# A change to a kernel

A Trainium2 kernel in raw Bass. Each change is traced through the code before it is run; then its result is given, and at the end why.

## The inputs

From the reference program:

~~~python
D_MODEL = 1024
BATCH = 1
SEQ = 512
DEPTH = 2
GLA_HEADS = 4
GLA_DK = 64
GLA_DV = 128
GLA_RANK = 16
GLA_TAU = 16.0
GLA_CHUNK = 64
DIFF_HEADS = 4
DIFF_DH = 64
DIFF_DV = 2 * DIFF_DH
Q_BLOCK = 128
A_QK = GLA_HEADS * GLA_DK
A_V = GLA_HEADS * GLA_DV
B_QK = DIFF_HEADS * 2 * DIFF_DH
B_V = DIFF_HEADS * DIFF_DV
EVEN_IN = 2 * A_QK + 2 * A_V + GLA_RANK + 2 * B_QK + B_V
EVEN_MIX = A_V + B_V
DIL_PATTERNS = ((128, 1), (512, 4), (2048, 16))
DIL_GROUPS = 3
DIL_HEADS = 4
DIL_DH = 128
ODD_IN = DIL_GROUPS * 3 * DIL_HEADS * DIL_DH
ODD_MIX = DIL_HEADS * DIL_DH
D_FF = 2816
CONV_W = 3
EPS = 1e-6
N_EVEN = (DEPTH + 1) // 2
N_ODD = DEPTH // 2
GRID_W = 64
CTX_LEN = 256
HEAD_DIM = 64
ATTN_WIDTH = D_MODEL // 2
N_Q_HEADS = ATTN_WIDTH // HEAD_DIM
N_KV_HEADS = 2
Q_GROUP = N_Q_HEADS // N_KV_HEADS
KV_WIDTH = N_KV_HEADS * HEAD_DIM
ATTN_SCALE = HEAD_DIM ** -0.5
ROPE_THETA = 10000.0
POOL_WINDOWS = (2, 4, 8, 16)
POOL_WIDTH = D_MODEL - ATTN_WIDTH
CHUNK = 128
N_MOD = 9
def setup_inputs(seed=0):
    out = dict(first_inputs(seed))
    for name, value in second_inputs(seed + 1).items():
        if name != "x":
            out[name + "_2"] = value
    return out
def setup_inputs(seed=0):
    import zlib
    import numpy as np
    out = dict(_drawn_inputs(seed))
    spreads = {}
    factors = {'norm_ffn': 2.999,
     'ev_b_a': 2.961,
     'ev_gla_gain': 6.311,
     'ev_dq_gain': 4.566,
     'ev_dk_gain': 4.969,
     'ev_lq1': 6.184,
     'ev_lk1': 8.0,
     'ev_diff_gain': 4.793,
     'od_q_gain': 8.0,
     'od_k_gain': 8.0,
     'ffn_conv_b': 6.192,
     'ctx_2': 8.0,
     'c_ctx_2': 4.253,
     'b_mod_2': 5.589,
     'norm_g_2': 3.245,
     'qk_norm_g_2': 8.0,
     'pool_scale_2': 8.0,
     'v_norm_g_2': 21.575,
     'b_sp_2': 31.081,
     'ev_lq2': 8.0,
     'ev_lk2': 8.0}
    for name, (base, spread) in spreads.items():
        noise = np.random.default_rng([zlib.crc32(name.encode()), seed]).standard_normal(out[name].shape)
        drawn = base * np.exp(spread * noise) if base else spread * noise
        out[name] = __import__('jax').numpy.asarray(drawn.astype(out[name].dtype))
    for name, factor in factors.items():
        out[name] = (out[name] * factor).astype(out[name].dtype)
    return out
~~~

## The kernel

This version passes the check below. Parts that the changes do not touch are left out, as marked.

~~~python
from contextlib import ExitStack
import numpy as np
import concourse.bass as bass
from concourse import mybir
F32 = mybir.dt.float32
F32R = mybir.dt.float32r
U32 = mybir.dt.uint32
ALU = mybir.AluOpType
ACT = mybir.ActivationFunctionType
AX_X = mybir.AxisListType.X
P = 128
D = 1024
DC = D // P
S = 512
TT = S // P
# ... lines 16 to 18 left out
SLAB = 2048
WPOOL = 512
# ... lines 21 to 27 left out
PLAN = {}
# ... lines 29 to 32 left out
    PLAN[_name] = (_n, _k)
# ... lines 34 to 39 left out
HALVED = {"cffn0": ("even_out", 0, "conv0"), "mix1": ("conv0", 30, "odd_in0"), "cffn1": ("odd_out", 0, "conv1"),
          "m01": ("ffn00", 30, "a_in"), "m02": ("a_out", 0, "ffn01"), "m10": ("ffn01", 30, "ffn10"),
          "m11": ("ffn10", 30, "c_in"), "m12": ("c_out", 0, "ffn11")}
EXTRA = {}
for _name, (_last, _i, _next) in HALVED.items():
    assert PLAN[_next][0] == PLAN[_last][0] + _i + 4
    for _j in range(2):
# ... lines 47 to 52 stand in the diff
    return row.rearrange("p (r n) -> p r n", r=4)[:, :, a // 4:(a + HS) // 4]
def by_class(norm, run):
    return run.rearrange("p (n r) -> p r n", r=4) if norm in IN_CLASSES else run
def class_blocks(norm, run):
# ... lines 57 to 72 left out
HALVED_AT = {NORM_ROUND[n]: HALVED[n][:2] for n in HALVED}
# ... lines 74 to 82 left out
SPLIT = {}
# ... lines 84 to 88 left out
    SPLIT[_name] = (_n, _k)
# ... lines 90 to 101 left out
KE_GLA, KE_SCAN, NEVEN = 0, 128, 640
# ... lines 103 to 113 left out
def build(nc, w_rank, stream, mod_stream, c_rows, params, xT, ctxT, keep, k_even, k_odd, k_a, w_a2, pool_w, w_spT, b_sp, out):
    def ts(i, n):
        return bass.ts(i, n)
    with ExitStack() as es:
# ... lines 118 to 128 left out
        h_hi = sb("h_hi", [P, DC, S], F32R)
        h_lo = sb("h_lo", [P, DC, S], F32R)
        raw = sb("raw", [P, 2, SLAB])
        whi = sb("whi", [P, 2, SLAB], F32R)
        wlo = sb("wlo", [P, 2, SLAB], F32R)
        stg_r, sq_r = scope([("stg_r", [P, 2, S], F32R), ("sq_r", [P, 2, S], F32R)])
        stg = sb("stg", [P, 2, S])
# ... lines 136 to 146 left out
        small = sb("small", [P, 64])
# ... lines 148 to 161 left out
        (aq, ak, sag, bq, bk, av, bv, arT, wa2, ke, gt, decay, attm, gb, kk, kkT, gst) = scope([
            ("aq", [P, 2, S]), ("ak", [P, 2, S]), ("sag", [P, 4, S]), ("bq", [P, 4, S]), ("bk", [P, 4, S]),
            ("av", [P, TT, S]), ("bv", [P, TT, S]), ("arT", [16, S]), ("wa2", [16, 256]), ("ke", [P, NEVEN]),
            ("gt", [P, 4, S]), ("decay", [P, 2, 8]), ("attm", [P, 2, S]), ("gb", [P, 2, S]), ("kk", [P, 2, S]),
            ("kkT", [P, 2, S]), ("gst", [P, 2, 7, P])])
        _, *dtmp = scope([("below", [P, 24 * S + S + 256 + NEVEN + 4 * S + 16 + 2 * S]),
                          ("dP", [P, 2, 2 * S]), ("dW", [P, 2, S]), ("dWT", [P, 2, S])])
        oq, okk, ov, ko, ko_r, oP, oW, oWT, oo = scope([
# ... lines 170 to 184 left out
        aux = bank[4:8]
# ... lines 186 to 191 left out
        stg_ready = sem("stg_ready")
        hi_done = sem("hi_done")
        lo_done = sem("lo_done")
# ... lines 195 to 229 left out
        sem_diff, sem_odd, sem_a = att_sems("diff"), att_sems("odd"), att_sems("rope")
        hn = hn_sems("hn")
        HN, PARTS = {}, {}
# ... lines 233 to 244 left out
        gla = {k: sem(f"gla_{k}") for k in ("la", "abs", "b", "eb", "kk", "turned", "copied", "kv", "state", "att",
                                            "masked", "out", "taken", "lastdiff")}
        lam_sem = {k: sem(f"lam_{k}") for k in ("prod", "sum", "exp")}
        rope = {k: sem(f"rope_{k}") for k in ("rot", "done")}
        poolm = {k: sem(f"poolm_{k}") for k in ("diff", "mixed")}
        cmix = {k: sem(f"cmix_{k}") for k in ("ss", "rs", "v", "mixed", "sv", "u")}
        DIFF_U = [(hd, t) for hd in range(4) for t in range(TT)]
        ODD_U = [(hh, r) for hh in range(2) for r in range(4)]
# ... lines 253 to 255 left out
        def x_ready(e, norm, c, first_half=False):
# ... lines 257 to 278 left out
        def projections_taken(e, name):
            n = ("even_in", "odd_in0", "odd_in1", "a_in2").index(name) + 1
            e.wait_ge(evac_act, n)
            e.wait_ge(evac_dve, n)
        block = es.enter_context(nc.Block())
        @block.sync
        def _(sp):
            for c in range(DC):
                sp.dma_start(x[:, c, :], xT[c * P:(c + 1) * P, :]).then_inc(x_loaded[c], 16)
            sp.dma_start(raw[:, 0, 0:NRANK], w_rank).then_inc(raw_loaded[0], 16)
            sp.dma_start(raw[:, 1, :], stream[0]).then_inc(raw_loaded[1], 16)
            def load(s, slot, at):
                sp.wait_ge(wlo_done, s - 1)
                sp.wait_ge(wlo_pool_done, s - 1)
                sp.dma_start(raw[:, slot, :], at).then_inc(raw_loaded[slot], 16)
# ... lines 294 to 300 left out
            first = slab_of("conv1", 8)
            loads(2, first)
            sp.wait_ge(stg_ready, SPLIT["conv1"][0] + 1)
# ... lines 304 to 310 left out
        def _(pe):
# ... lines 312 to 330 left out
            def unit_ready(norm, u):
                pe.wait_ge(hi_done, SPLIT[norm][0] + u + 1)
                pe.wait_ge(lo_done, SPLIT[norm][0] + u + 1)
            def stat(norm, k):
# ... lines 335 to 339 left out
                mm(aux[0][:, a:b], mean_of[D], ss[:, a:b], start=True, stop=True).then_inc(stat_done, 1)
            def first_pair(norm):
# ... lines 342 to 360 left out
                for kc in range(DC):
                    unit_ready(norm, kc)
                    for i in range(2):
                        half_out(n0 + i, kc, DC, (0, 1), h_hi, h_lo, 0, norm)
                    if norm in HALVED and kc == 4:
                        stat(norm, 1)
                for i in range(2):
                    for kc in range(DC):
                        if i == 0:
# ... lines 370 to 379 stand in the diff
                        last = half_out(s0 + i, kc, K, (0, 1), a_hi, a_lo, 0)
                    last.then_inc(half_done, 1)
                for i in (2, 3):
                    s = s0 + i
                    for j in range(2):
                        for kc in range(K):
                            w = slice(kc * 256 + j * P, kc * 256 + (j + 1) * P)
                            last = three(aux[i][:, j * HS:j * HS + HS], w_hi(s)[:, w], w_lo(s)[:, w],
                                         a_hi[:, kc, HS:], a_lo[:, kc, HS:], kc == 0, kc == K - 1)
                    last.then_inc(slab_done, 1)
                    if i == 2:
                        stat(norm, 0)
                first_pair(norm)
            def slab_out(s, slot, a_hi, a_lo, K, T, js=(0, 1), split0=None, after={}):
                slab_split(s)
                for kc in range(K):
                    if split0 is not None:
                        pe.wait_ge(hi_done, split0 + kc + 1)
                        pe.wait_ge(lo_done, split0 + kc + 1)
                    for j in js:
                        o = acc[slot][j][:, 0:T]
                        hi, lo = w_tile(whi, slot, kc, j), w_tile(wlo, slot, kc, j)
                        mm(o, hi, a_hi[:, kc, 0:T], start=(kc == 0), stop=False)
                        mm(o, hi, a_lo[:, kc, 0:T], start=False, stop=False)
                        last = mm(o, lo, a_hi[:, kc, 0:T], start=False, stop=(kc == K - 1))
                    if kc == K - 1:
                        last.then_inc(slab_done, 1)
                    if kc in after:
                        after[kc]()
            def slab_tokens(s, slot, tiles, col0=0, ncol=256, after={}):
                slab_split(s)
                for i, tok in enumerate(tiles):
                    o = acc[slot][i // 2][:, 256 * (i % 2):256 * (i % 2) + ncol]
                    for kc in range(DC):
                        w_h = whi[:, slot, kc * 256 + col0:kc * 256 + col0 + ncol]
                        w_l = wlo[:, slot, kc * 256 + col0:kc * 256 + col0 + ncol]
                        a_h, a_l = h_hi[:, kc, tok], h_lo[:, kc, tok]
                        mm(o, a_h, w_h, start=(kc == 0), stop=False)
                        mm(o, a_l, w_h, start=False, stop=False)
                        last = mm(o, a_h, w_l, start=False, stop=(kc == DC - 1))
                    if i == len(tiles) - 1:
                        last.then_inc(slab_done, 1)
                    if i in after:
                        after[i]()
# ... lines 424 to 448 left out
            def last_round(name, T, after=None):
                s = slab_of(name, 30)
                for i in range(4):
                    slab_out(s + i, (s + i) % 2, mid_hi[:, 0], mid_lo[:, 0], 6, T,
                             split0=SPLIT[name][0] + 16 if i == 0 else None)
# ... lines 454 to 457 left out
            def head_stats(name, tiles, width, T=S):
                for i in tiles:
                    n = HN[name][0] + i
                    o = aux[n % 2][:, 0:T]
                    if n not in PARTS:
                        pe.wait_ge(hn["sq"], n + 1)
                        mm(o, mean_of[width], sq[:, n % 2, 0:T], start=True, stop=True).then_inc(hn["stat"], 1)
                        continue
                    pe.wait_ge(hn["hi"], PARTS[n] + 1)
                    pe.wait_ge(hn["lo"], PARTS[n] + 1)
                    mm(o, mean_r[width][:], sq_hi(n, T), start=True, stop=False)
                    mm(o, mean_r[width][:], sq_lo(n, T), start=False, stop=True).then_inc(hn["stat"], 1)
            def attention(sems, n0, end, scores, nblocks, w_ap, mix):
                def score(n):
                    if n >= n0 + 2:
                        pe.wait_ge(sems["probs"], n - 1)
                    scores(n, acc[n % 2]).then_inc(sems["scores"], 1)
                def turn(n):
                    pe.wait_ge(sems["weights"], n + 1)
                    if n >= 1:
                        pe.wait_ge(sems["copied"], n)
                    for b in range(nblocks(n)):
                        last = nc.tensor.transpose(aux[b // 4][:, (b % 4) * P:(b % 4) * P + P],
                                                   w_ap[:, n % 2, b * P:(b + 1) * P], ident)
                    last.then_inc(sems["turned"], 1)
                def mixed(n):
                    pe.wait_ge(sems["copied"], n + 1)
                    mix(n).then_inc(sems["mixed"], 1)
                score(n0)
                score(n0 + 1)
                for n in range(n0, end):
                    if n + 2 < end:
                        score(n + 2)
                    turn(n)
                    if n > n0:
                        mixed(n - 1)
                mixed(end - 1)
# ... lines 495 to 501 left out
            mm(aux[2][:, 0:2], ones, small[:, 0:2], start=True, stop=True).then_inc(lam_sem["sum"], 1)
# ... lines 503 to 508 left out
            for p in range(2):
                mm(aux[2 + p][:], wa2[:, p * P:(p + 1) * P], arT[:], start=True, stop=True).then_inc(gla["la"], 1)
# ... lines 511 to 525 left out
            def gla_att(p):
# ... lines 527 to 529 left out
                else:
                    pe.wait_ge(gla["taken"], 2)
# ... lines 532 to 554 left out
            toks = [slice(t * P, (t + 1) * P) for t in range(TT)]
            for i in (3, 4):
                slab_tokens(s + i, (s + i) % 2, toks)
# ... lines 558 to 560 left out
                     8: {1: lambda: gla_att(0)}, 9: {1: lambda: gla_out(0)}, 10: {1: lambda: gla_att(1)}}
            for i in range(5, 11):
                slab_out(s + i, (s + i) % 2, h_hi, h_lo, DC, S, after=steps[i])
                if i >= 8:
# ... lines 565 to 571 stand in the diff
            pe.wait_ge(hn["out"], HN["qk"][0] + 8)
            def diff_scores(n, dst):
                hd, t = DIFF_U[n]
                for c in range(2):
                    mask(dst[c][:, t * P:(t + 1) * P], causal_r[:])
                for c in range(2):
                    last = onto_mask(dst[c][:, 0:(t + 1) * P], bq[64 * c:64 * c + 64, hd, t * P:(t + 1) * P],
                                     bk[64 * c:64 * c + 64, hd, 0:(t + 1) * P])
                return last
            def diff_mix(n):
                hd, t = DIFF_U[n]
                if t == 0 and hd >= 2:
                    pe.wait_ge(sem_diff["taken"], hd - 1)
                for b in range(t + 1):
                    last = mm(aux[2 + hd % 2][:, t * P:(t + 1) * P], bv[:, b, hd * P:(hd + 1) * P],
# ... lines 587 to 594 stand in the diff
                s = slab_of(f"odd_in{ps}")
                for i in range(6):
                    if ps or i >= 2:
                        slab_out(s + i, (s + i) % 2, h_hi, h_lo, DC, S)
                    if i:
                        head_stats(f"odd{ps}", [2 * i - 2, 2 * i - 1], 128)
                for g in range(3):
                    slab_tokens(s + 6 + g, (s + 6 + g) % 2, toks)
# ... lines 603 to 605 left out
                pe.wait_ge(hn["out"], HN[f"odd{ps}"][0] + 12)
                def odd_scores(n, dst):
                    hh, r = ODD_U[n % 8]
                    mask(dst[0], ko_r[:, KO_NEAR + r * S:KO_NEAR + (r + 1) * S])
                    mask(dst[1][:, 0:2 * P], ko_r[:, KO_G1:KO_G1 + 2 * P])
                    onto_mask(dst[0], oq[:, hh, r * P:(r + 1) * P], okk[:, hh, :])
                    for g in (1, 2):
                        last = onto_mask(dst[1][:, (g - 1) * P:g * P], oq[:, 2 * g + hh, r * P:(r + 1) * P],
                                         okk[:, 2 * g + hh, r * P:(r + 1) * P])
                    return last
# ... lines 616 to 622 stand in the diff
                        last = mm(o, v, oWT[:, n % 2, b * P:(b + 1) * P], start=(b == 0), stop=(b == 5))
                    return last
                pe.wait_ge(masks_ready, 5)
                attention(sem_odd, 8 * ps, 8 * ps + 8, odd_scores, lambda n: 6, oW, odd_mix)
            halved("cffn1", h_hi, h_lo, 4, SPLIT["odd"][0])
            ffn("conv1", S, lead=2)
            last_round("conv1", S, after="ctx0")
            ffn("ctx_ffn", CTX, split_h=SPLIT["ctx0"][0], middle="m00")
# ... lines 631 to 637 left out
            slot = (s + 2) % 2
# ... lines 639 to 653 left out
            def rotate(i):
                pe.wait_ge(hn["out"], HN["a"][0] + i + 1)
# ... lines 656 to 658 left out
                mm(aux[2 + i % 2][:], ka[:, KA_ROT:KA_ROT + P], src, start=True, stop=True).then_inc(rope["rot"], 1)
# ... lines 660 to 668 left out
            slot = s % 2
# ... lines 670 to 687 left out
            pe.wait_ge(hn["out"], HN["ctx"][0] + 1)
# ... lines 689 to 757 left out
            slab_out(s + 7, (s + 7) % 2, h_hi, h_lo, DC, S,
                     after={2: lambda: c_mixes(0, 4), 5: lambda: c_mix(4), 7: lambda: c_mixes(5, 8)})
# ... lines 760 to 763 left out
        def _(act):
# ... lines 765 to 814 left out
            def halved(norm, then=None):
                s0 = slab_of(*HALVED[norm][:2])
                for i in range(2):
                    split_next(s0 + i)
                    square(norm, 2 * i)
                    square(norm, 2 * i + 1)
                split_extra(s0 + 4)
                load_ln_exp()
                square(norm, 4)
                square(norm, 5)
                split_extra(s0 + 5)
                square(norm, 6)
                square(norm, 7)
                inverse(norm, 0)
                square(norm, 8)
                square(norm, 9)
                for u in range(4):
                    unit_hi(norm, u)
                square(norm, 10)
                square(norm, 11)
                for u in range(4, 8):
                    unit_hi(norm, u)
                inverse(norm, 1)
                for u in range(8, 16):
                    unit_hi(norm, u)
                    if u == 13 and then is not None:
                        A(small[:, 63:64], par[:, PC["eps"]:PC["eps"] + 1], then)
            hn_count = [0]
            def split_hi(n, dst, T=S):
                act.wait_ge(stg_ready, n + 1)
                A(dst, stg[:, n % 2, 0:T], ACT.Copy).then_inc(hi_done, 1)
            def head_square(n, src, T=S):
                if n >= 2:
                    act.wait_ge(hn["stat"], n - 1)
                A(sq[:, n % 2, 0:T], src, ACT.Square).then_inc(hn["sq"], 1)
                if n in PARTS:
                    act.wait_ge(hn["sq"], n + 1)
                    A(sq_hi(n, T), sq[:, n % 2, 0:T], ACT.Copy).then_inc(hn["hi"], 1)
            def head_inverse(n, T=S):
                act.wait_ge(hn["stat"], n + 1)
                if n >= 2:
                    act.wait_ge(hn["out"], n - 1)
                r = rstd[:, n % 2, 0:T]
                inv_rms(aux[n % 2][:, 0:T], r, r).then_inc(hn["rstd"], 1)
# ... lines 859 to 869 left out
            def head_norm(name, srcs, ready):
                n0 = HN[name][0]
                cnt = len(srcs)
                for i in range(cnt + 1):
                    if i < cnt:
                        ready(i)
                        head_square(n0 + i, srcs[i])
                    if i:
                        head_inverse(n0 + i - 1)
                hn_count[0] = n0 + cnt
# ... lines 880 to 951 left out
            def attention(sems, n0, end, width, ncomp, p_ap, wt_ap, after=None):
                def expo(n):
                    act.wait_ge(sems["negmax"], n + 1)
                    if n >= n0 + 2:
                        act.wait_ge(sems["weights"], n - 1)
                    b = n % 2
                    for c in range(ncomp):
                        w = width(n)
                        last = A(p_ap[:, b, c * S:c * S + w], flat[b][:, c * S:c * S + w], ACT.Exp,
                                 bias=small[:, SM_MAX + 2 * b + c:SM_MAX + 2 * b + c + 1],
                                 accum_out=small[:, SM_SUM + 4 * b + c:SM_SUM + 4 * b + c + 1])
                    last.then_inc(sems["probs"], 1)
                def copy(n):
                    act.wait_ge(sems["turned"], n + 1)
                    if n >= 2:
                        act.wait_ge(sems["mixed"], n - 1)
                    w = width(n)
                    A(wt_ap[:, n % 2, 0:w], flat[2][:, 0:w], ACT.Copy).then_inc(sems["copied"], 1)
                expo(n0)
                for n in range(n0, end):
                    if n + 1 < end:
                        expo(n + 1)
                    copy(n)
                    if after is not None:
                        after(n)
# ... lines 977 to 990 left out
            A(whi[:, 0, 0:NRANK], raw[:, 0, 0:NRANK], ACT.Copy).then_inc(whi_done, 1)
            act.wait_ge(raw_loaded[1], 16)
            A(whi[:, 1, :], raw[:, 1, :], ACT.Copy).then_inc(whi_done, 1)
# ... lines 994 to 1001 left out
            A(small[:, 2:4], aux[2][:, 0:2], ACT.Exp).then_inc(lam_sem["exp"], 1)
# ... lines 1003 to 1006 left out
            def gla_pair(p):
# ... lines 1008 to 1012 left out
                A(kk[:, p, :], gt[:, 1, :], ACT.Ln, bias=ones[:, 0:1]).then_inc(gla["abs"], 1)
# ... lines 1014 to 1019 left out
                A(gt[:, 3, :], gt[:, 2, :], ACT.Exp, scale=1.0 / 16).then_inc(gla["lastdiff"], 1)
# ... lines 1021 to 1032 left out
            for p in range(2):
                act.wait_ge(gla["turned"], p + 1)
                A(kkT[:, p, :], aux[2 + p][:], ACT.Copy).then_inc(gla["copied"], 1)
# ... lines 1036 to 1050 left out
            head_norm("gla", [gt[:, j, :] for j in range(4)], ready=lambda i: act.wait_ge(gla["taken"], i + 1))
            tokens_out(bv, 12, 1)
            projections_taken(act, "even_in")
            def diff_out(hd):
                act.wait_ge(sem_diff["mixed"], 4 * hd + 4)
                A(bq[:, hd, :], aux[2 + hd % 2][:], ACT.Copy).then_inc(sem_diff["taken"], 1)
            def diff_after(n):
                if n % 4 == 0 and n:
                    diff_out(n // 4 - 1)
                if n % 3 == 0 and 3 <= n <= 12:
                    j = n // 3 - 1
# ... lines 1062 to 1070 stand in the diff
            halved("mix1")
            act.wait_ge(slab_done, slab_of("odd_in0"))
            act.dma_start(ko[:], k_odd).then_inc(stage_loaded, 16)
            for ps in range(2):
                nm = f"odd_in{ps}"
                if ps:
                    act.wait_ge(sem_odd["mixed"], 8)
                for i in range(6):
                    qk, j = (oq, okk)[i % 2], 2 * (i // 2)
                    take(nm, i, qk[:, j, :])
                    head_step(f"odd{ps}", 2 * i, slab_of(nm, i), [qk[:, j, :], qk[:, j + 1, :]])
                for g in range(3):
                    s = slab_of(nm, 6 + g)
                    act.wait_ge(slab_done, s + 1)
                    ins = A(ov[:, g, 0:2, :], acc[s % 2][0][:].rearrange("p (t n) -> p t n", n=256), ACT.Copy)
                    if g == 2:
                        ins.then_inc(evac_act, 1)
                    split_next(s)
# ... lines 1089 to 1097 stand in the diff
                    square("ctx0", k)
                load_ln_exp()
            ffn("conv1", "conv", S, 1, early=ctx_squares)
            split_next(slab_of("conv1", 30))
# ... lines 1102 to 1133 left out
            for c in range(4):
                A(hc_hi[:, c, :], cx[:, c, :], ACT.Copy).then_inc(hc_hi_done, 1)
            take("a_in", 2, kall[:, CTX:])
            head_step("a", 4, slab_of("a_in", 2), [kall[:, CTX:]])
            for c in range(4, 8):
                A(hc_hi[:, c, :], cx[:, c, :], ACT.Copy).then_inc(hc_hi_done, 1)
# ... lines 1140 to 1148 left out
            def a_exp(n):
# ... lines 1150 to 1153 left out
                A(aP[:, b, :], flat[b][:, 0:768], ACT.Exp, bias=small[:, SM_MAX + b:SM_MAX + b + 1],
                  accum_out=small[:, SM_SUM + 4 * b:SM_SUM + 4 * b + 1]).then_inc(sem_a["probs"], 1)
            def a_copy(k):
# ... lines 1157 to 1160 left out
                A(aWT[:, n % 4, c:c + 384], aux[k % 3][:, 0:384], ACT.Copy).then_inc(sem_a["copied"], 1)
# ... lines 1162 to 1206 left out
            for t in range(2):
                A(vt[:, t, :], vt[:, t, :], ACT.Copy, scale=vss[:, 8 + t:9 + t]).then_inc(cmix["v"], 1)
# ... lines 1209 to 1211 left out
            def c_hi(j):
                act.wait_ge(stg_ready, SPLIT["c"][0] + j + 1)
                A(h_hi[:, j, :], u[:, j, :], ACT.Copy).then_inc(hi_done, 1)
# ... lines 1215 to 1226 left out
        def _(dve):
# ... lines 1228 to 1232 left out
                dve.wait_ge(dve_step, step[0])
            WD = SLAB - WPOOL
            def split_next(s, i2=0):
# ... lines 1236 to 1242 stand in the diff
                    dve.wait_ge(hi_done, n - 1)
                    dve.wait_ge(lo_done, n - 1)
            def split_extra(s):
                dve.wait_ge(whi_done, s + 1)
                V.tensor_tensor(w_lo(s)[:, 0:WD], raw[:, s % 2, 0:WD], w_hi(s)[:, 0:WD].bitcast(F32),
                                ALU.subtract).then_inc(wlo_done, 1)
# ... lines 1249 to 1254 left out
            def unit_y(norm, u):
# ... lines 1256 to 1260 left out
                if free > 0:
                    dve.wait_ge(hi_done, free)
                    dve.wait_ge(lo_done, free)
                V.scalar_tensor_tensor(out=class_blocks(norm, stgh[:, u % 4, :]),
                                       in0=by_class(norm, res[TOKENS[norm]][:, c, a:b]), scalar=norm_scale(norm, c),
                                       in1=by_class(norm, rstd[:, RSTD_SLOT[norm], a:b]), op0=ALU.mult, op1=ALU.mult)\
                    .then_inc(stg_ready, 1)
            def unit_lo(norm, u):
                c, a, b = UNITS[norm][u]
                dve.wait_ge(hi_done, SPLIT[norm][0] + u + 1)
                y, hi = class_blocks(norm, stgh[:, u % 4, :]), half_cols(norm, h_hi[:, c, :], a).bitcast(F32)
                dst, shift = half_cols(norm, h_lo[:, c, :], a), norm_shift(norm, c)
                if shift is None:
                    V.tensor_tensor(dst, y, hi, ALU.subtract).then_inc(lo_done, 1)
                else:
                    V.scalar_tensor_tensor(out=dst, in0=y, scalar=shift, in1=hi, op0=ALU.add, op1=ALU.subtract)\
                        .then_inc(lo_done, 1)
# ... lines 1278 to 1284 left out
            def residual_half(s, r, gate, first_half, order):
# ... lines 1286 to 1290 left out
                for j in range(2):
# ... lines 1292 to 1294 left out
                    ps = acc[s % 2][j][:, 0:HS] if first_half else aux[s - slab_of(*HALVED_AT[r])][:, j * HS:j * HS + HS]
# ... lines 1296 to 1302 left out
            def halved(norm, gate):
                r, s0 = NORM_ROUND[norm], slab_of(*HALVED[norm][:2])
                halves = 2 * list(HALVED).index(norm)
                for i in range(2):
                    residual((s0, i), r, S, gate)
                    if i:
                        add_square(norm, 2)
                    add_square(norm, 2 * i + 1)
                split_extra(s0 + 4)
                for i in (2, 3):
                    residual_half(s0 + i, r, gate, True, halves + i - 1)
                    add_square(norm, 2 * i)
                    add_square(norm, 2 * i + 1)
                split_extra(s0 + 5)
                residual_half(s0 + 2, r, gate, False, None)
                unit_y(norm, 0)
                unit_y(norm, 1)
                unit_lo(norm, 0)
                unit_y(norm, 2)
                unit_lo(norm, 1)
                add_square(norm, 8)
                add_square(norm, 9)
                unit_y(norm, 3)
                unit_lo(norm, 2)
                residual_half(s0 + 3, r, gate, False, None)
                unit_y(norm, 4)
                unit_lo(norm, 3)
                unit_y(norm, 5)
                unit_lo(norm, 4)
                add_square(norm, 10)
                add_square(norm, 11)
                for u in range(6, 16):
                    unit_y(norm, u)
                    unit_lo(norm, u - 1)
                unit_lo(norm, 15)
            def residual(s, r, T, gate):
                i = s[1]
                dve.wait_ge(slab_done, s[0] + i + 1)
                for j in range(2):
# ... lines 1342 to 1344 left out
                    ps, y = acc[(s[0] + i) % 2][j][:, 0:T], res[T]
# ... lines 1346 to 1449 left out
            def head_out(name, i, src, gain, dst, T=S):
                n = HN[name][0] + i
                dve.wait_ge(hn["rstd"], n + 1)
                V.scalar_tensor_tensor(out=dst, in0=src, scalar=gain, in1=rstd[:, n % 2, 0:T], op0=ALU.mult,
                                       op1=ALU.mult).then_inc(hn["out"], 1)
            def head_norm(name, srcs, gain):
                for i, src in enumerate(srcs):
                    if HN[name][0] + i in PARTS:
                        square_lo(name, i)
                        if i == 0:
                            continue
                        head_out(name, i - 1, srcs[i - 1], gain, srcs[i - 1])
                        if i == len(srcs) - 1:
                            head_out(name, i, src, gain, src)
                    else:
                        head_out(name, i, src, gain, src)
            def attention(sems, n0, end, ncomp, p_ap, w_ap, nblocks, after, last_slab):
# ... lines 1467 to 1545 left out
            def gla_pair(p):
# ... lines 1547 to 1556 left out
                V.tensor_tensor(gt[:, 2, :].rearrange("p (n c) -> p n c", c=64),
                                g3[:, :, 63:64].to_broadcast([P, 8, 64]), g3, ALU.subtract).then_inc(gla["b"], 1)
                dve.wait_ge(gla["lastdiff"], p + 1)
                V.tensor_tensor(kk[:, p, :], ak[:, p, :], gt[:, 3, :], ALU.mult).then_inc(gla["kk"], 1)
                V.scalar_tensor_tensor(out=aq[:, p, :], in0=aq[:, p, :], scalar=0.125, in1=gt[:, 0, :],
                                       op0=ALU.mult, op1=ALU.mult).then_inc(gla["eb"], 1)
                V.tensor_tensor(ak[:, p, :], ak[:, p, :], gt[:, 1, :], ALU.mult).then_inc(gla["eb"], 1)
# ... lines 1564 to 1595 left out
            def gla_take(hd):
                dve.wait_ge(gla["out"], hd + 1)
                V.tensor_copy(gt[:, hd, :], aux[2 + hd % 2][:]).then_inc(gla["taken"], 1)
# ... lines 1599 to 1635 left out
            dve.wait_ge(gla["taken"], 4)
            gg = PC["gla_gain"]
            head_norm("gla", [gt[:, j, :] for j in range(4)], par[:, gg:gg + 1])
            tokens_out(bv, 12, 1)
# ... lines 1640 to 1659 stand in the diff
            halved("mix1", None)
            for ps in range(2):
                nm = f"odd_in{ps}"
                if ps:
                    dve.wait_ge(sem_odd["mixed"], 8)
                def odd_out(i):
                    qk, j = (oq, okk)[i % 2], 2 * (i // 2)
                    gain = (small[:, 21:22], par[:, PC["odk"]:PC["odk"] + 1])[i % 2]
# ... lines 1668 to 1678 left out
                for g in range(3):
# ... lines 1680 to 1683 left out
                        ins.then_inc(evac_dve, 1)
                    else:
                        split_next(s)
# ... lines 1687 to 1705 stand in the diff
                for k in range(1, 8):
                    add_square("ctx0", k)
            def ctx_units(k):
# ... lines 1709 to 1785 left out
            def a_take(j):
# ... lines 1787 to 1789 left out
                V.tensor_copy(stg[:, (n0 + k) % 2, :], aux[3][:]).then_inc(stg_ready, 1)
            def pool_out(g):
# ... lines 1792 to 1794 left out
                V.tensor_scalar(stg[:, (n0 + 3 + g) % 2, :], acc[g // 2][g % 2][:], par[:, pc:pc + 1], None, ALU.mult)\
                    .then_inc(stg_ready, 1)
# ... lines 1797 to 1803 left out
            def a_weights(n):
# ... lines 1805 to 1811 left out
                V.tensor_scalar(aW[:, b, :], aP[:, b, :], small[:, 44:45], None, ALU.mult).then_inc(sem_a["weights"], 1)
# ... lines 1813 to 1844 left out
            def c_gate(g):
# ... lines 1846 to 1854 left out
                V.tensor_tensor(u[:, g, :], sv[:, g % 2, :], u[:, g, :], ALU.mult).then_inc(stg_ready, 1)
            def c_lo(j):
                dve.wait_ge(hi_done, n0 + j + 1)
                V.tensor_tensor(h_lo[:, j, :], u[:, j, :], h_hi[:, j, :].bitcast(F32), ALU.subtract).then_inc(lo_done, 1)
# ... lines 1859 to 1872 left out
        def _(pool):
            G = nc.gpsimd
            WD = SLAB - WPOOL
            step = [0]
            def link(ins):
# ... lines 1878 to 1888 stand in the diff
                G.tensor_tensor(w_lo(s)[:, WD:], raw[:, s % 2, WD:], w_hi(s)[:, WD:].bitcast(F32), ALU.subtract)\
                    .then_inc(wlo_pool_done, 1)
            def splits(s0, n):
# ... lines 1892 to 1896 left out
                        split_extra(s)
                    return
                loop = max(0, min(n, NSLAB - 2 - s0)) // 2
# ... lines 1900 to 1911 stand in the diff
                    pool.wait_ge(hi_done, n + 1)
                    G.tensor_tensor(h_lo[:, c, 0:T], stg[:, n % 2, 0:T], h_hi[:, c, 0:T].bitcast(F32), ALU.subtract)\
                        .then_inc(lo_done, 1)
            def ffn(name, T):
                s0, n0 = slab_of(name), SPLIT[name][0]
# ... lines 1917 to 1923 stand in the diff
                                            mid_hi[:, slot_mid, bass.ds(2 * i + j, 1), 0:T].bitcast(F32),
                                            ALU.subtract).then_inc(lo_done, 1)
                up(s0, 0, 8, 0)
# ... lines 1927 to 1930 left out
                splits(s0 + 30, 4)
            pool.wait_ge(whi_done, 1)
            G.tensor_tensor(wlo[:, 0, HR:NRANK], raw[:, 0, HR:NRANK], whi[:, 0, HR:NRANK].bitcast(F32), ALU.subtract)\
# ... lines 1934 to 1945 stand in the diff
            ffn("ffn00", S)
            splits(slab_of("a_in"), 6)
            projections_taken(pool, "a_in2")
            pool.wait_ge(stage_loaded, 80)
            W = 16 + S
            for g, win in enumerate(POOL_WINDOWS):
# ... lines 1952 to 1960 left out
                G.tensor_tensor(pd[:, g, :], pd[:, g, :], pp[:, g, 8:8 + S], ALU.subtract).then_inc(poolm["diff"], 1)
# ... lines 1962 to 1995 left out
    for ps in range(2):
# ... lines 1997 to 2044 left out
def constants():
# ... lines 2046 to 2054 left out
    even = np.zeros((P, NEVEN), np.float32)
    even[:, KE_GLA:KE_GLA + P] = (p[:, None] <= p[None]) & (p[:, None] // 64 == p[None] // 64)
    even[:, KE_SCAN:KE_SCAN + S] = t[None] % 64 != 0
    odd = np.zeros((P, NODD), np.float32)
# ... lines 2059 to 2076 left out
    for g, w in enumerate(POOL_WINDOWS):
        count = np.clip(t + w // 2, 0, S) - np.clip(t - w // 2, 0, S)
        a[:, KA_CNT + g * S:KA_CNT + (g + 1) * S] = 1.0 / count
    return keep, even, odd, a
def kernel(**inputs):
# ... lines 2082 to 2084 left out
    keep, even, odd, rotary = constants()
# ... lines 2086 to 2107 left out
~~~

## The check

Each version is built for the chip and then run in the instruction-level simulator with its race detector on. The run must end, and the outputs must be finite and agree with the reference within bounds. A version can fail by a data race, a semaphore race, a deadlock, NaN or inf, wrong values, a read of memory that it has not written, or a refusal by the build. The simulator fills memory that was never written with NaN and refuses most reads of bytes that still belong to an earlier tile.

## Change 1, to the kernel above

~~~diff
--- before.py
+++ after.py
@@ -47,6 +47,9 @@
         EXTRA[PLAN[_next][0] + _j] = _j
 HS = S // 2
 IN_CLASSES = ("mix1",)
+def dve_part(s):
+    first, count = PLAN["ctx_ffn"]
+    return SLAB - (WPOOL // 2 if first <= s < first + count else WPOOL)
 def half_cols(norm, row, a):
     if norm not in IN_CLASSES:
         return row[:, a:a + HS]
@@ -370,10 +373,11 @@
                             unit_ready(norm, 8 + kc)
                         last = half_out(n0 + i, kc, DC, (0, 1), h_hi, h_lo, HS, norm)
                     last.then_inc(slab_done, 1)
-            def halved(norm, a_hi, a_lo, K, split0):
+            def halved(norm, a_hi, a_lo, K, split0, after={}):
                 s0 = slab_of(*HALVED[norm][:2])
                 for i in range(2):
-                    slab_out(s0 + i, (s0 + i) % 2, a_hi, a_lo, K, S, split0=split0 if i == 0 else None)
+                    slab_out(s0 + i, (s0 + i) % 2, a_hi, a_lo, K, S, split0=split0 if i == 0 else None,
+                             after=after if i == 0 else {})
                 for i in (2, 3):
                     slab_split(s0 + i)
                     for kc in range(K):
@@ -565,7 +569,7 @@
                     head_stats("qk", [2 * i - 16, 2 * i - 15], 64)
             slab_tokens(s + 11, (s + 11) % 2, toks, after={0: lambda: gla_out(1)})
             head_stats("qk", [6, 7], 64)
-            slab_tokens(s + 12, (s + 12) % 2, toks, after={0: lambda: head_stats("gla", [0, 1], 128),
+            slab_tokens(s + 12, (s + 12) % 2, toks, after={1: lambda: head_stats("gla", [0, 1], 128),
                                                            2: lambda: head_stats("gla", [2, 3], 128)})
             projections_taken(pe, "even_in")
             pe.wait_ge(hn["rstd"], HN["gla"][0] + 4)
@@ -587,8 +591,8 @@
                               dtmp[2][:, n % 2, b * P:(b + 1) * P], start=(b == 0), stop=(b == t))
                 return last
             attention(sem_diff, 0, 16, diff_scores, lambda n: DIFF_U[n][1] + 1, dtmp[1], diff_mix)
-            head_stats("diff", range(4), 128)
-            halved("cffn0", h_hi, h_lo, DC, SPLIT["even"][0])
+            halved("cffn0", h_hi, h_lo, DC, SPLIT["even"][0],
+                   after={i: (lambda i=i: head_stats("diff", [i], 128)) for i in range(4)})
             ffn("conv0", S, lead=2)
             last_halved("conv0", "mix1")
             for ps in range(2):
@@ -616,7 +620,7 @@
                 def odd_mix(n):
                     hh, r = ODD_U[n % 8]
                     if r == 0 and n // 4 >= 2:
-                        pe.wait_ge(sem_odd["taken"], n // 4 - 1)
+                        pe.wait_ge(stg_ready, SPLIT["odd"][0] + n // 4 - 1)
                     o = aux[2 + hh % 2][:, r * P:(r + 1) * P]
                     for b in range(6):
                         v = ov[:, 0, b, hh * P:(hh + 1) * P] if b < 4 else ov[:, b - 3, r, hh * P:(hh + 1) * P]
@@ -1062,9 +1066,16 @@
                     split_hi(SPLIT["even"][0] + j, h_hi[:, j, :])
             attention(sem_diff, 0, 16, lambda n: (DIFF_U[n][1] + 1) * P, 2, dtmp[0], dtmp[2], diff_after)
             diff_out(3)
-            head_norm("diff", [bq[:, j, :] for j in range(4)], ready=lambda i: act.wait_ge(sem_diff["taken"], i + 1))
-            for j in range(4):
-                split_hi(SPLIT["even"][0] + 4 + j, h_hi[:, 4 + j, :])
+            for i in range(5):
+                if i < 4:
+                    act.wait_ge(sem_diff["taken"], i + 1)
+                    head_square(HN["diff"][0] + i, bq[:, i, :])
+                if i:
+                    head_inverse(HN["diff"][0] + i - 1)
+                if i >= 2:
+                    split_hi(SPLIT["even"][0] + 2 + i, h_hi[:, 2 + i, :])
+            hn_count[0] = HN["diff"][0] + 4
+            split_hi(SPLIT["even"][0] + 7, h_hi[:, 7, :])
             act.dma_start(mraw[:, 0], mod_stream[0]).then_inc(mod_loaded[0], 16)
             halved("cffn0", ACT.Silu)
             ffn("conv0", "conv", S, 0)
@@ -1089,9 +1100,14 @@
                     if g == 0:
                         head_step(f"odd{ps}", 12, s, [])
                 projections_taken(act, nm)
-                attention(sem_odd, 8 * ps, 8 * ps + 8, lambda n: 768, 1, oP, oWT)
-            for j in range(4):
-                split_hi(SPLIT["odd"][0] + j, h_hi[:, j, :])
+                def odd_hi(j):
+                    act.wait_ge(stg_ready, SPLIT["odd"][0] + j + 1)
+                    A(h_hi[:, j, :], oo[:, j, :], ACT.Copy).then_inc(hi_done, 1)
+                def odd_units(n):
+                    if n in (8, 9, 13):
+                        odd_hi({8: 0, 9: 1, 13: 2}[n])
+                attention(sem_odd, 8 * ps, 8 * ps + 8, lambda n: 768, 1, oP, oWT, odd_units)
+            odd_hi(3)
             halved("cffn1", ACT.Silu)
             def ctx_squares():
                 for k in range(8):
@@ -1236,7 +1252,8 @@
                 if s + 2 < NSLAB:
                     dve.wait_ge(whi_done, s + 3 + i2)
                     dve.wait_ge(slab_done, s + 1 + i2)
-                    V.tensor_tensor(wlo[:, s % 2, 0:WD], raw[:, s % 2, 0:WD], whi[:, s % 2, 0:WD].bitcast(F32),
+                    w = slice(0, dve_part(s))
+                    V.tensor_tensor(wlo[:, s % 2, w], raw[:, s % 2, w], whi[:, s % 2, w].bitcast(F32),
                                     ALU.subtract).then_inc(wlo_done, 1)
             def stg_free(n):
                 if n >= 2:
@@ -1640,20 +1657,15 @@
             projections_taken(dve, "even_in")
             n0 = SPLIT["even"][0]
             dve.wait_ge(hn["out"], HN["gla"][0] + 4)
-            def diff_after(n):
-                if n % 3 == 1 and n <= 10:
-                    j = n // 3
-                    stg_free(n0 + j)
-                    V.tensor_tensor(stg[:, (n0 + j) % 2, :], gt[:, j, :], sag[:, j, :], ALU.mult).then_inc(stg_ready, 1)
-            attention(sem_diff, 0, 16, 2, dtmp[0], dtmp[1], lambda n: DIFF_U[n][1] + 1, diff_after,
+            attention(sem_diff, 0, 16, 2, dtmp[0], dtmp[1], lambda n: DIFF_U[n][1] + 1, lambda n: None,
                       slab_of("even_in", 12))
             dve.wait_ge(sem_diff["taken"], 4)
             def free(i):
                 stg_free(n0 + 4 + i)
-            head_norm("diff", [bq[:, j, :] for j in range(4)], small[:, 6:7])
-            dve.wait_ge(hn["out"], HN["diff"][0] + 4)
             for j in range(4):
+                head_out("diff", j, bq[:, j, :], small[:, 6:7], bq[:, j, :])
                 free(j)
+                dve.wait_ge(hn["out"], HN["diff"][0] + j + 1)
                 V.tensor_copy(stg[:, (n0 + 4 + j) % 2, :], bq[:, j, :]).then_inc(stg_ready, 1)
             halved("cffn0", None)
             ffn("conv0", "conv", S, 0, None)
@@ -1687,19 +1699,21 @@
                     if g == 0:
                         odd_out(5)
                 projections_taken(dve, nm)
+                def odd_lo(j):
+                    dve.wait_ge(hi_done, SPLIT["odd"][0] + j + 1)
+                    V.tensor_tensor(h_lo[:, j, :], oo[:, j, :], h_hi[:, j, :].bitcast(F32), ALU.subtract)\
+                        .then_inc(lo_done, 1)
                 def odd_after(n):
                     hh, r = ODD_U[n % 8]
                     if r == 3:
                         dve.wait_ge(sem_odd["mixed"], n + 1)
                         V.tensor_copy(oo[:, n // 4, :].rearrange("p (n r) -> p r n", r=4),
-                                      aux[2 + hh][:].rearrange("p (r n) -> p r n", r=4)).then_inc(sem_odd["taken"], 1)
+                                      aux[2 + hh][:].rearrange("p (r n) -> p r n", r=4)).then_inc(stg_ready, 1)
+                if n in (9, 10, 14):
+                    odd_lo({9: 0, 10: 1, 14: 2}[n])
                 attention(sem_odd, 8 * ps, 8 * ps + 8, 1, oP, oW, lambda n: 6, odd_after,
                           slab_of(nm, 8))
-            dve.wait_ge(sem_odd["taken"], 4)
-            n0 = SPLIT["odd"][0]
-            for j in range(4):
-                stg_free(n0 + j)
-                V.tensor_copy(stg[:, (n0 + j) % 2, :], oo[:, j, :]).then_inc(stg_ready, 1)
+            odd_lo(3)
             halved("cffn1", None)
             def before_last_round():
                 adapt([(0, 0, 0, 1), (1, 0, 1, 1), (2, 0, 0, 0), (3, 0, 1, 0)], [(0, 0, 0, 1), (1, 0, 0, 0)])
@@ -1878,11 +1892,11 @@
                 step[0] += 1
                 ins.then_inc(pool_step, 1)
                 pool.wait_ge(pool_step, step[0])
-            def split_w(slot, whi_at, done_at):
+            def split_w(slot, whi_at, done_at, wd=WD):
                 pool.wait_ge(whi_done, whi_at)
                 if done_at is not None:
                     pool.wait_ge(slab_done, done_at)
-                G.tensor_tensor(wlo[:, slot, WD:], raw[:, slot, WD:], whi[:, slot, WD:].bitcast(F32), ALU.subtract)\
+                G.tensor_tensor(wlo[:, slot, wd:], raw[:, slot, wd:], whi[:, slot, wd:].bitcast(F32), ALU.subtract)\
                     .then_inc(wlo_pool_done, 1)
             def split_extra(s):
                 pool.wait_ge(whi_done, s + 1)
@@ -1900,12 +1914,12 @@
                 if loop > 1:
                     with pool.Fori(0, loop) as i:
                         for j in range(2):
-                            split_w((s0 + j) % 2, s0 + j + 3 + 2 * i, s0 + j + 1 + 2 * i)
+                            split_w((s0 + j) % 2, s0 + j + 3 + 2 * i, s0 + j + 1 + 2 * i, dve_part(s0))
                 else:
                     loop = 0
                 for s in range(s0 + 2 * loop, s0 + n):
                     if s + 2 < NSLAB:
-                        split_w(s % 2, s + 3, s + 1)
+                        split_w(s % 2, s + 3, s + 1, dve_part(s))
             def split_h(name, T=S, first=0, count=8):
                 for c in range(first, first + count):
                     n = SPLIT[name][0] + c
@@ -1917,7 +1931,7 @@
                 def up(s, c0, cnt, slot_mid):
                     with pool.Fori(0, cnt // 2) as i:
                         for j in range(2):
-                            split_w((s + j) % 2, s + j + 3 + 2 * i, s + j + 1 + 2 * i)
+                            split_w((s + j) % 2, s + j + 3 + 2 * i, s + j + 1 + 2 * i, dve_part(s0))
                             pool.wait_ge(hi_done, n0 + c0 + j + 1 + 2 * i)
                             G.tensor_tensor(mid_lo[:, slot_mid, bass.ds(2 * i + j, 1), 0:T],
                                             stg[:, (n0 + c0 + j) % 2, 0:T].unsqueeze(1),
@@ -1934,12 +1948,22 @@
                 .then_inc(wlo_pool_done, 1)
             split_w(1, 2, None)
             splits(slab_of("even_in"), 13)
-            split_h("even", count=4)
+            projections_taken(pool, "even_in")
+            n0 = SPLIT["even"][0]
+            for j in range(4):
+                if j == 0:
+                    pool.wait_ge(hn["out"], HN["gla"][0] + 4)
+                if j >= 2:
+                    pool.wait_ge(hi_done, n0 + j - 1)
+                    pool.wait_ge(lo_done, n0 + j - 1)
+                G.tensor_tensor(stg[:, (n0 + j) % 2, :], gt[:, j, :], sag[:, j, :], ALU.mult).then_inc(stg_ready, 1)
+                if j:
+                    split_h("even", first=j - 1, count=1)
+            split_h("even", first=3, count=1)
             split_h("even", first=4, count=4)
             splits(slab_of("even_out"), 4)
             ffn("conv0", S)
             splits(slab_of("odd_in0"), 18)
-            split_h("odd", count=4)
             splits(slab_of("odd_out"), 4)
             ffn("conv1", S)
             ffn("ctx_ffn", CTX)
~~~

### Trace

1. The hunks, in order.
- `dve_part(s)`: a new column split of `wlo`. It is 2048-256=1792 inside `ctx_ffn` and 1536 elsewhere.
- PE `halved` gains `after`, passed to `slab_out` for i=0.
- The gla `head_stats` callback moves from token tile 0 to tile 1.
- The diff `head_stats` (`aux[0..1]`) moves into the first `cffn0` slab.
- `odd_mix` now waits on `stg_ready` in place of `sem_odd["taken"]`.
- ACT diff: `head_norm` is unrolled and interleaved with `split_hi`.
- ACT odd: `odd_hi(j)` writes `h_hi[:, j]` from `oo`. It is called by `odd_units` and once after the loop.
- DVE `split_next` uses `dve_part(s)`.
- DVE diff: the `gt*sag` products leave `diff_after`, and head outputs alternate with `stg` copies.
- DVE odd: `odd_lo(j)` writes `h_lo[:, j]` and increments `lo_done`. The `stg` copies go.
- Pool: `split_w` takes `wd`, `gt*sag` arrives, and `split_h("odd", count=4)` goes.

2. Do the two parts of `wlo` still meet? For s in `ctx_ffn`, DVE writes `slice(0, 1792)` and Pool writes `wlo[:, slot, 1792:]`. In Pool `up` the argument is `dve_part(s0)`, with s0 the start of the plan entry. In `splits` the Fori uses `dve_part(s0)`, and the tail uses `dve_part(s)`. The printed calls each stay inside one plan entry or in non-`ctx_ffn` entries, where the value is 1536. No overlap or gap appears on the printed lines.

3. Pool `gt*sag`: are the inputs and the slot ready? `projections_taken(pool, "even_in")` follows PE's last even_in slab, so earlier readers of `h_hi`, `h_lo` and `stg` are finished. `pool.wait_ge(hn["out"], HN["gla"][0] + 4)` covers `gt`. For j=2 the waits are hi_done and lo_done at n0+1. ACT gives the first at n=3 of the diff attention. Pool's own `split_h` for unit 0, run at j=1, gives the second. The pool lo pass reads `stg` only after `hi_done`, and ACT's `split_hi` waited on `stg_ready` first, so Pool's write then read is ordered through ACT. All operands are in SBUF, so Pool may take them. `gt` and `sag` lie inside the `below` span of dtmp (24S, ..., 4S), so `dP` does not cover them.

4. Can `stg_ready` from DVE (unit 4) be counted ahead of Pool's unit 3? DVE first passes `dve.wait_ge(sem_diff["taken"], 4)`. ACT issues that last increment in `diff_out(3)`, after `split_hi` of unit 3 at n=12, which waited for `stg_ready` n0+4. So Pool's four increments come earlier.

5. The diff tail, run by hand. ACT: square 0; square 1, inverse 0; square 2, inverse 1, split 4; square 3, inverse 2, split 5; inverse 3, split 6; split 7. DVE j=0 needs rstd 0 and gives stg unit 4 before ACT's split 4. DVE j=2 runs `free(2)`, needing hi_done n0+5, which is split 4. DVE j=3 needs inverse 3 and split 5, both reachable. PE runs the statistics after kc=0..3, where only units 0..3 are awaited, and kc=4 awaits unit 4. The loop does not close on itself. Whether diff numbers sit in `PARTS`, which would need `square_lo`, is in left-out lines and cannot be settled.

6. The gla callback at tile 1 still precedes tile 2's `[2, 3]`, so statistics stay in the order 0,1,2,3.

7. Odd, PE and ACT side. `odd_after` increments `stg_ready` at n=3, 7, 11, 15. PE at n=8 waits for base+1 and at n=12 for base+2, supplied at n=3 and n=7. ACT `odd_hi(0)` at n=8 needs base+1, `odd_hi(1)` at n=9 base+2, `odd_hi(2)` at n=13 base+3 (from n=11), and `odd_hi(3)` base+4. `hi_done` therefore reaches base+4.

8. Odd, DVE side: who calls `odd_lo(0)`, `(1)`, `(2)`? The lines are
`def odd_after(n):` at 16 columns, its body at 20, then `if n in (9, 10, 14):` again at 16 columns. The test is thus not in the body of `odd_after`. It runs once per pass of `for ps in range(2)`, before `attention(...)`, with whatever `n` the surrounding scope holds. The callback that gets n=9, 10, 14 contains only the `r == 3` copy.

9. What is that outer `n`? The lines that could bind it (233 to 244, and others in the DVE block) are left out. Case one: it is bound to a value outside {9, 10, 14}. Then `odd_lo` runs only as `odd_lo(3)`. Case two: it is 9, 10 or 14. Then at ps=0 DVE waits `hi_done` >= base+1 or more before the first odd attention. ACT's `odd_hi` needs `stg_ready` from DVE's own `odd_after`, which comes later, so DVE stops for ever. Case three: it is unbound, and tracing the kernel raises a Python error.

10. Case one followed to the end. Pool's `split_h("odd", count=4)` is removed, so `lo_done` for odd comes only from DVE. `odd_lo(3)` waits for hi_done base+4 and gives one increment: lo_done = base+1. PE enters `halved("cffn1", ..., 4, SPLIT["odd"][0])`. kc=0 needs base+1 and passes, reading an old `h_lo[:, 0]`. kc=1 needs base+2. DVE has moved to its own `halved("cffn1", None)`, whose `residual` waits `slab_done >= s0 + 1`, and PE gives that only at kc=3. Its `unit_lo` increments come after it. Pool's next `lo_done` increments are in `ffn("conv1", S)`, behind `hi_done` counts past base+4, which ACT's later units depend on the same slab to reach. PE, DVE, ACT and Pool all wait.

11. Could the stale `h_lo[:, 0]` be reported first? Its old bytes were written in an earlier phase and the last increment seen by PE orders them, so the read is finite and ordered. No output is reached, so the stop is what shows.

12. Weighing: everything in steps 2 to 7 closes on printed lines, apart from the `PARTS` question. The misplaced `if` leaves three `lo_done` increments missing, or blocks DVE earlier. Every bound value of `n` ends in a wait that nothing meets, on every schedule. Only an unbound name would turn it into a build failure. The forecast is a deadlock at the first `cffn1` slab, with PE waiting for `lo_done`.

Verdict before the run: it deadlocks (chance of passing: 3 in 100).

### Result

The version deadlocked.

~~~text
DeadlockException: Deadlock detected!
simulate(): machine quiescent with 18 timeline(s) still parked — deadlock:
  Core 0: PE waits for PL, PL waits for ACT, ACT waits for PE.
  The program has branches, so an instruction said to be still to come may never run.
  Core 0: PE is stuck at I-4826 (Matmult, kernel.py:406): lo_done (Sem109) is 79 and must be >= 80. PL I-26160 (TensorTensor, kernel.py:1936) would add 1, but comes 13 instructions after I-26134, where PL is stuck; 155 more instructions would add to it.
  Core 0: PL is stuck at I-26134 (EventSemaphore, just before kernel.py:1899): whi_done (Sem102) is 71 and must be >= 72. ACT I-16267 (Activation, kernel.py:779) would add 1, but ACT is stuck at it; 169 more i
~~~

## Trying a fix

Steps 8 and 10 found this fault. PE's `lo_done` 79 against 80 fits the single `odd_lo(3)`, likely with base 78. PL's `whi_done` 71 against 72 belongs to the ring behind PE. The misplaced `if n in (9, 10, 14):` must enter `odd_after`. The message is cut.

~~~diff
--- before.py
+++ after.py
@@ -1710,6 +1710,6 @@
                         V.tensor_copy(oo[:, n // 4, :].rearrange("p (n r) -> p r n", r=4),
                                       aux[2 + hh][:].rearrange("p (r n) -> p r n", r=4)).then_inc(stg_ready, 1)
-                if n in (9, 10, 14):
-                    odd_lo({9: 0, 10: 1, 14: 2}[n])
+                    if n in (9, 10, 14):
+                        odd_lo({9: 0, 10: 1, 14: 2}[n])
                 attention(sem_odd, 8 * ps, 8 * ps + 8, 1, oP, oW, lambda n: 6, odd_after,
                           slab_of(nm, 8))
~~~

With the test inside the callback, DVE supplies units 0, 1 and 2 during the second odd attention and unit 3 after it, so `lo_done` reaches base+4. ACT supplies the matching `hi_done` at n=8, 9 and 13, one callback earlier each time. The risk is a new wait inside DVE's attention loop, whose body is left out, or a later fault not yet reached. The callback lag looks sufficient, so passing is likely. Chance of passing: 88 in 100.

The patched version passed the check.

The patched version passed in the simulator (not run on a chip). The patch cures the fault: both lines now stand in the body of `odd_after`, and the three missing increments are issued. Only the place of these two lines changes, so no part of the change is given up. The run bears out the forecast that the callback's lag suffices; DVE's attention loop is left out, so that was a guess.

## Why change 1 failed

The rule is in the code: a wait for at least a count needs the increments up to that count, and none of them may depend on an instruction that the waiting engine reaches only after the wait. Before the change Pool's `split_h("odd", count=4)` gave all four `lo_done` increments for these units, so PE's waits for kc=0 to kc=3 were met.

A chip would hang as well (not run): the Trainium skill's page on debugging hangs lists unsatisfiable semaphore waits as a cause.

The trace in hindsight. Steps 8 and 10 decided it, and they hold: the callback lacks the three calls, and `lo_done` stops at base+1.

Step 9 left the outer `n` open because its binding is not printed. The result settles case one, since the version was built and PE reached `cffn1`. Step 10 placed Pool's next `lo_done` behind `hi_done` waits; the message shows Pool held earlier, in `split_w`. The `PARTS` doubt of step 5 rested on left-out lines; the patched version passes with those lines as they are, in the simulator only. The stale read of `h_lo[:, 0]` in steps 10 and 11 is gone in the patched version, where `odd_lo(0)` writes it first.

To carry over. When a producer of semaphore increments moves into a callback, check by indentation that the calls lie inside the callback body, then count the increments that can come before each of the consumer's waits.
